# A change to a kernel

A Trainium2 kernel in raw Bass. Each change is traced through the code before it is run; then its result is given, and at the end why.

## The inputs

From the reference program:

~~~python
D_MODEL = 1024
BATCH = 1
SEQ = 512
DEPTH = 2
ATT_HEADS = 8
ATT_KV_GROUPS = 2
ATT_HPG = ATT_HEADS // ATT_KV_GROUPS
HEAD_DIM = 64
D_ATT = ATT_HEADS * HEAD_DIM
D_KV = ATT_KV_GROUPS * HEAD_DIM
N_BRANCH = 3
CMP_LEN = 32
CMP_STRIDE = 16
CMP_HIDDEN = 256
SLC_BLOCK = 64
SLC_TOPN = 16
WINDOW = 512
Q_BLOCK = 128
SEL_FORCE = 1.0e4
REL_BUCKETS = 32
REL_MAX_DIST = 128
GMLP_GROUPS = 4
GMLP_GROUP_DIM = 64
D_GMLP = GMLP_GROUPS * GMLP_GROUP_DIM
GMLP_CHUNK = 128
SSM_HEADS = 4
SSM_HEAD_DIM = 64
D_SSM = SSM_HEADS * SSM_HEAD_DIM
SSM_GROUPS = 2
SSM_STATE = 128
SSM_CONV = 4
SSM_CHUNK = 256
D_XBC = D_SSM + 2 * SSM_GROUPS * SSM_STATE
D_MIX = D_ATT + D_GMLP + D_SSM
D_ATT_IN = D_ATT + 6 * D_KV + ATT_HEADS * N_BRANCH
D_GMLP_IN = 2 * D_GMLP
D_SSM_IN = D_SSM + D_XBC + SSM_HEADS
D_IN = D_ATT_IN + D_GMLP_IN + D_SSM_IN
D_FF = 2816
N_SUB = 3
ALPHA = (2 * DEPTH) ** 0.25
BETA = (8 * DEPTH) ** -0.25
LN_EPS = 1e-5
_first_inputs = first_inputs
D_MIX_2 = D_MODEL
def setup_inputs(seed=0):
    out = dict(first_inputs(seed))
    for name, value in second_inputs(seed + 1).items():
        if name != "x":
            out[name + "_2"] = value
    return out
def setup_inputs(seed=0):
    import zlib
    import numpy as np
    out = dict(_drawn_inputs(seed))
    spreads = {}
    factors = {'dn_norm_g_2': 5.558, 'sc_norm_g_2': 3.063, 'norm2_g_2': 2.956, 'final_norm_g_2': 2.863}
    for name, (base, spread) in spreads.items():
        noise = np.random.default_rng([zlib.crc32(name.encode()), seed]).standard_normal(out[name].shape)
        drawn = base * np.exp(spread * noise) if base else spread * noise
        out[name] = __import__('jax').numpy.asarray(drawn.astype(out[name].dtype))
    for name, factor in factors.items():
        out[name] = (out[name] * factor).astype(out[name].dtype)
    return out
~~~

## The kernel

This version passes the check below. Parts that the changes do not touch are left out, as marked.

~~~python
import math
from collections import namedtuple
from contextlib import ExitStack, contextmanager
import numpy as np
import concourse.bass as bass
from concourse import mybir
F32 = mybir.dt.float32
F32R = mybir.dt.float32r
ALU = mybir.AluOpType
ACT = mybir.ActivationFunctionType
AX = mybir.AxisListType
P = 128
# ... lines 13 to 15 left out
DT = D // P
# ... lines 17 to 22 left out
HEADS, GROUPS, HD = 8, 2, 64
HPG = HEADS // GROUPS
KV = GROUPS * HD
N_BRANCH = 3
# ... lines 27 to 44 left out
DH, DHD, DCONV = 4, 128, 4
# ... lines 46 to 122 left out
    for _ in range(n):
# ... lines 124 to 337 left out
class Ada:
    def __init__(self, M, I, columns, finished):
        self.columns, self.finished = columns, finished
        self.M, self.I, self.pieces = M, I, len(columns) * (DT // ADA_K)
# ... lines 342 to 373 left out
    def places(self):
        at, out = 0, []
        for part, l, s in self.finished:
            out.append((part, l, s, at))
            at += 16 if part == "shift" else 8
        return out, at
    def finish_dve(self, dve, S):
# ... lines 381 to 383 left out
        for part, l, s, at in self.places()[0]:
            shift, scale, gate = (self.sums[:, 24 * s + 8 * w:24 * s + 8 * (w + 1)] for w in range(3))
            bias = [M.columns[:, l, 24 * s + 8 * w:24 * s + 8 * (w + 1)] for w in range(3)]
            first, second = M.mod[:, at:at + 8], M.mod[:, at + 8:at + 16]
# ... lines 388 to 409 left out
    def store(self, sp, S):
        sp.wait_ge(S.mod_copied, 1)
        for part, l, s, at in self.places()[0]:
            w, n = (slice(0, 2), 16) if part == "shift" else (slice(2, 3), 8)
            sp.dma_start(self.M.mod_dram[l, s, w].rearrange("w (d n) -> (w d) n", n=P),
                         self.M.mod_rows[at:at + n, :]).then_inc(S.mod_stored, 16)
# ... lines 416 to 437 left out
        sb = tensors(nc, memory, tag + "_")
# ... lines 439 to 718 left out
        sb = tensors(nc, memory, tag + "_")
# ... lines 720 to 742 left out
def ffn(nc, M, I, tag, w_gate, w_up, w_down, boundary, mine, ahead=None, ada=None, residual=None, hid=None, carried=True):
# ... lines 744 to 746 left out
    with ExitStack() as memory, stage(nc, tag, signals, mine) as (block, S):
        sb, sr = tensors(nc, memory, tag + "_"), rounded(nc, memory, tag + "_")
# ... lines 749 to 790 left out
        if ada:
            @block.gpsimd
            def _(pool):
                for n in range(ada.pieces):
# ... lines 795 to 798 left out
        ada_at = [f * ada.pieces // ada_last for f in range(ada_last + 1)] if ada else None
# ... lines 800 to 930 left out
def load_chunk(sp, M, landed, pieces, c):
    slot = M.raw[:, c % 2].rearrange("p (k n) -> p k n", k=DT)
    for cols, src in pieces[c]:
        sp.dma_start(slot[:, :, cols], src).then_inc(landed[c % 2], 16)
def chunks_ahead(nc, M, tag, pieces):
    first = lambda M: M.raw[:, 0].rearrange("p (k n) -> p k n", k=DT)[:, :, 0:P]
    return Ahead(nc, tag, lambda sp, landed: [load_chunk(sp, M, landed, pieces, c) for c in range(2)], first=first, count=16 * len(pieces[0]))
class Chunks:
    WIDTH = 256
    FIRST = [slice(0, HALF), slice(HALF, DT)]
    def __init__(self, nc, memory, tag, M, pieces, landed):
        self.M, self.pieces, self.landed = M, pieces, landed
        self.raw = M.raw[:].rearrange("p s (k n) -> p s k n", k=DT)
        self.high, self.low = (rounded(nc, memory, tag + "_")(name, 2, DT, self.WIDTH) for name in ("w_high", "w_low"))
        self.width = [max(cols.stop for cols, _ in p) for p in pieces]
        self.landings = [16 * sum(len(pieces[j]) for j in range(c % 2, c + 1, 2)) for c in range(len(pieces))]
    def load_all(self, sp, S, first, ahead):
        for c in range(first, len(self.pieces)):
# ... lines 949 to 952 left out
            load_chunk(sp, self.M, self.landed, self.pieces, c)
        if ahead is not None:
            sp.wait_ge(S.w_split, len(self.pieces) - 1)
# ... lines 956 to 976 left out
def project(nc, M, I, tag, chunks, tiles, others=(), mine=None, ahead=None, dve_steps=None, act_steps=None, residual=None, pe_steps=None,
            banks=8, more="", last_others=(), late_others=(), taps=(), residual_from=1):
    last_tile = [max(n for n, t in enumerate(tiles) if t[0] == c) for c in range(len(chunks))]
    engine_of = [t[3] for t in tiles]
# ... lines 981 to 984 left out
    with ExitStack() as memory, stage(nc, tag, signals, mine) as (block, S):
# ... lines 986 to 1013 left out
        def _(pe):
            for n, (c, cols, i, _, _) in enumerate(tiles):
                if pe_steps and n in pe_steps:
                    pe_steps[n](pe, S)
                if c and tiles[n - 1][0] != c:
# ... lines 1019 to 1035 left out
        def _(act):
            W.first_high(act, S)
            W.round_high(act, S, 1)
            for n, (c, _, i, engine, evacuate) in enumerate(tiles):
# ... lines 1040 to 1048 left out
        def _(dve):
# ... lines 1050 to 1052 left out
            for n, (c, _, i, engine, evacuate) in enumerate(tiles):
# ... lines 1054 to 1074 left out
EARLY, LATE = [0, 12, 4, 5, 1], [9, 10, 11, 2, 3, 6, 7, 8]
# ... lines 1076 to 1078 left out
def mixer1_tiles(A, order):
# ... lines 1080 to 1088 left out
                    tensor=half.tensor, offset=half.offset + parity,
                    ap=[list(half.ap[0]), [2, CMP_LEN // 2], [CMP_STRIDE, N_CMP]]))
            return ins
        return evacuate
    def copy_to(dst):
        return lambda dve, ps, i: dve.tensor_copy(dst, ps[:, 0:dst.shape[-1]])
    def act_tile(dst, a, n):
        return lambda act, ps, i: act.copy(dst[:, i, a:a + n], ps[:, 0:n])
    tiles = [(a // 2, cols(P * (a % 2), P), None, "act", q_tile(a)) for a in range(HPG)]
    tiles += [(2 + j, cols(P * g, P), None, "dve", blocks(j, g)) for j in range(2) for g in range(GROUPS)]
    tiles += [(4, cols(P, KV), None, "act", lambda act, ps, i: act.copy(A.vT[:, 0, :], ps))]
    tiles += [(4, cols(0, P), None, "dve", copy_to(A.ksT[:]))]
    tiles += [(5, cols(P, KV), None, "act", lambda act, ps, i: act.copy(A.vT[:, 1, :], ps))]
    tiles += [(5, cols(0, P), None, "dve", copy_to(A.kwT[:]))]
    tiles += [(6 + half, cols(0, 256), i, "act", act_tile(A.uv, 256 * half, 256))
              for half in range(2) for i in range(TT)]
    tiles += [(8, cols(P * c, P), None, "act", lambda act, ps, i, c=c: act.copy(A.zT[:, c, :], ps)) for c in range(D_SSM // P)]
    tiles += [(9 + c // 2, cols(P * (c % 2), P), None, "dve", copy_to(A.raw[:, c, SCONV - 1:])) for c in range(XT)]
    tiles += [(12, cols(0, n_gates + SH), None, "act", lambda act, ps, i: act.copy(A.gates_dtT, ps[0:n_gates + SH, :]))]
    return [(order.index(c), *rest) for chunk in order for c, *rest in tiles if c == chunk]
def mixer1_project(nc, M, A, I, l, mine, ahead, residual):
    others = [(A.ws[:], I.gmlp_ws[l].rearrange("g t s -> t g s"))]
    others += [(A.cmp_pos[:, j, :], I.cmp_pe[l, j].rearrange("(m r) d -> (r d) m", r=2)) for j in range(2)]
    others += [(A.cmp_w2[:, j, :, g, :], I.cmp_w2[l, j].rearrange("(m p) d -> p m d", p=P))
               for j in range(2) for g in range(GROUPS)]
    others += [(A.cmp_b[HD * j:HD * (j + 1), :], I.cmp_b1[l, j].partition_broadcast(HD)) for j in range(2)]
    others += [(A.d_skip[HD * (h % 2):HD * (h % 2 + 1), h // 2:h // 2 + 1], I.ssm_d[l, h:h + 1].partition_broadcast(HD)) for h in range(SH)]
    others += [(A.norm_g[:], I.ssm_norm_g[l].rearrange("(g p) -> p g", p=P)),
               (A.conv_w[:], I.ssm_conv_w[l].rearrange("j (c p) -> p j c", p=P)),
               (A.conv_b[:], I.ssm_conv_b[l].rearrange("(c p) -> p c", p=P)),
               (A.ws_b[:], I.gmlp_bs[l].rearrange("g p -> p g"))]
    others += [(dst[:], vector[l].partition_broadcast(P)) for dst, vector in (
        (A.dt_bias, I.ssm_dt_bias), (A.a_log, I.ssm_a_log),
        (A.ln_g, I.gmlp_ln_g), (A.ln_b, I.gmlp_ln_b))]
    tiles, n_gates = mixer1_tiles(A, EARLY), HEADS * N_BRANCH
    n_gate = [n for n, t in enumerate(tiles) if t[0] == EARLY.index(12)][0]
    turned = M.ps[:, 7, 0:TT * (n_gates + SH)].rearrange("p (i n) -> p i n", i=TT)
    def turn_gates(pe, S):
        pe.wait_ge(S.act_evacuated, n_gate + 1)
        for i in range(TT):
            mm = pe.transpose(turned[:, i, :], A.gates_dtT[:, i * P:(i + 1) * P], M.ident[0:n_gates + SH, 0:n_gates + SH])
        mm.then_inc(S.gates_turned, 1)
    def gates(act, S):
        act.wait_ge(S.gates_turned, 1)
        act.activation(A.gates[:], turned[:, :, 0:n_gates], ACT.Sigmoid)
        act.copy(A.dt[:], turned[:, :, n_gates:])
    n_values = [min(n for n, t in enumerate(tiles) if t[0] == EARLY.index(c)) for c in (4, 5)]
    by_act = lambda n: sum(t[3] == "act" for t in tiles[:n + 1])
    def turn_values(b):
        def step(pe, S):
            pe.wait_ge(S.act_evacuated, by_act(n_values[b]))
            for i in range(TT):
                mm = pe.transpose(M.ps[:, 2 + b, i * P:(i + 1) * P], A.vT[:, b, i * P:(i + 1) * P], M.ident[:])
            mm.then_inc(S.values_turned, 1)
        return step
    def values(b):
        def step(act, S):
            act.wait_ge(S.values_turned, b + 1)
            act.copy((A.vs, A.vw)[b][:].rearrange("p i n -> p (i n)"), M.ps[:, 2 + b, :])
        return step
    project(nc, M, I, f"proj1_{l}", mixer1_part(I.w_in[l], EARLY), tiles, others=others, mine=mine, ahead=ahead,
            residual=residual, banks=7, more=" gates_turned values_turned",
            pe_steps={n_gate + 2: turn_gates, n_values[0] + 2: turn_values(0), n_values[1] + 2: turn_values(1)},
            act_steps={n_gate + 2: gates, n_values[0] + 2: values(0), n_values[1] + 2: values(1)},
            last_others=[(M.bias[:], M.bias_dram, ahead.landed[2])], residual_from=0)
PAIRS = CMP_LEN // 2
def compression_load(sp, M, landed, cmp_w1, n):
    slot = M.raw[:, n % 2].rearrange("p (m n) -> p m n", m=PAIRS // 2)
    src = cmp_w1[n % 2].rearrange("(m p) n -> p m n", p=P)[:, PAIRS // 2 * (n // 2):PAIRS // 2 * (n // 2 + 1), :]
    sp.dma_start(slot, src).then_inc(landed[n % 2], 16)
def compression_ahead(nc, M, tag, cmp_w1):
    return Ahead(nc, tag, lambda sp, landed: [compression_load(sp, M, landed, cmp_w1, n) for n in range(2)])
PIECES = 4
def dense_plan(tiles, room):
    pieces = []
    for n, t in enumerate(tiles):
        wide = t[2] is None
        step = 2 if wide else 4
        pieces += [((n, k, k + step), step * (0.68 if wide else 0.36)) for k in range(0, DT, step)]
    scale, plan, spent, given, at = sum(cost for _, cost in pieces) / sum(room), [], 0.0, 0.0, 0
    for r in room:
        given += r * scale
        here = []
        while at < len(pieces) and spent + pieces[at][1] / 2 <= given:
            spent += pieces[at][1]
            here.append(pieces[at][0])
            at += 1
        plan.append(here)
    plan[-1] += [piece for piece, _ in pieces[at:]]
    return plan
def mixer1_attend(nc, M, A, I, l, mine, ahead):
# ... lines 1180 to 1186 stand in the diff
    last_tile = [max(n for n, t in enumerate(tiles) if t[0] == c) for c in range(len(chunks))]
    engine_of = [t[3] for t in tiles]
    def evacuated(n):
        return engine_of[:n + 1].count(engine_of[n])
    signals = ("scores biased shifted probs turned first_copied second_copied pv weights weights_turned weights_copied summed mixed norm_chain product act_evacuated dve_evacuated "
               "cleared conv_chain convolved dt_chain dt_size dt_exp dt_plus dt_ln first_high first_split "
               "placed half_used v_gelu v_chain var_ready root_ready sums_col ws_turned" + SPLIT_SIGNALS)
    with ExitStack() as memory, stage(nc, f"attn_{l}", signals, mine) as (block, S):
        sb = tensors(nc, memory, f"attn_{l}_")
        W = Chunks(nc, memory, f"attn_{l}", M, chunks, mine.landed)
        first_tile = [min(n for n, t in enumerate(tiles) if t[0] == c) for c in range(len(chunks))]
        split_count = lambda c: 1 + PIECES * (c - 1)
        turned, top, shift = sb("turned", 2, GROUPS, T), sb("top", 4, GROUPS), sb("shift", 4, GROUPS)
        sums, denom = sb("sums", 4, GROUPS, 2), sb("denom", 4, 2, GROUPS)
        weights = sb("weights", 2, 2, P)
        done = {"act": S.act_evacuated, "dve": S.dve_evacuated}
        tile_of = lambda m: pairs[m // 2]
        keys = lambda m: (tile_of(m)[0] + 1) * P
        prob_rows = sb("probs", 6, T)
        probs = lambda m, g: prob_rows[:, 2 * (m % 3) + g, 0:keys(m)]
        acc = A.silz[:].rearrange("p i n -> p (i n)").rearrange("p (r t) -> p r t", t=T)
        first_silz = min(n for n, t in enumerate(tiles) if t[0] == LATE.index(8))
        last_uv = first_silz - 1
        xbc = A.raw[:, :, SCONV - 1:]
        @block.sync
        def _(sp):
            for c in range(2, len(chunks)):
                if c == 2:
                    sp.wait_ge(S.first_split, DT)
                else:
                    sp.wait_ge(S.w_split, split_count(c - 2))
                load_chunk(sp, M, mine.landed, chunks, c)
            sp.wait_ge(S.w_split, split_count(len(chunks) - 1))
            ahead.load(sp)
            sp.wait_ge(S.half_used, 1)
            for n in range(2, 4):
                compression_load(sp, M, ahead.landed, I.cmp_w1[l], n)
        @block.tensor
        def _(pe):
            def scores(m):
                i, a = tile_of(m)
                kT = (A.ksT, A.kwT)[m % 2]
                if m >= 1:
                    pe.wait_ge(S.biased, m)
                for g in range(GROUPS):
                    rows = slice(HD * g, HD * (g + 1))
                    mm = pe.matmul(M.ps[:, g, 0:keys(m)], A.qT[rows, a, i * P:(i + 1) * P], kT[rows, 0:keys(m)], start=True, stop=True)
                mm.then_inc(S.scores, 1)
            def turn(m):
                i, a = tile_of(m)
                pe.wait_ge(S.probs, m + 1)
                if m >= 1:
                    pe.wait_ge(S.first_copied, m)
                    pe.wait_ge(S.second_copied, m)
                for g in range(GROUPS):
                    for j in range(i + 1):
                        mm = pe.transpose(M.ps[:, 2 + g, j * P:(j + 1) * P], probs(m, g)[:, j * P:(j + 1) * P], M.ident[:])
                    mm.then_inc(S.turned, 1)
            def values(m):
                i, a = tile_of(m)
                p, b = m // 2, m % 2
                v = (A.vs, A.vw)[b]
                pe.wait_ge(S.first_copied, m + 1)
                pe.wait_ge(S.second_copied, m + 1)
                if b == 0 and p >= 2:
                    pe.wait_ge(S.mixed, p - 1)
                for j in range(i + 1):
                    for g in range(GROUPS):
                        mm = pe.matmul(M.ps[HD * g:HD * (g + 1), 4 + p % 2, P * b:P * (b + 1)], v[:, j, HD * g:HD * (g + 1)],
                                       turned[:, b, g, j * P:(j + 1) * P], start=(j == 0), stop=(j == i), skip_group_check=True)
                mm.then_inc(S.pv, 1)
            def turn_weights(p):
                pe.wait_ge(S.weights, p + 1)
                for b in range(2):
                    mm = pe.transpose(M.ps[:, 4 + p % 2, P * (2 + b):P * (3 + b)],
                                      weights[:, p % 2, b, :], M.ident[:])
                mm.then_inc(S.weights_turned, 1)
            def dense(half):
                for n, begin, end in (plan[half] if half < 2 * N else []):
                    c, cols, i, _, _ = tiles[n]
                    if begin == 0 and n and tiles[n - 1][0] != c:
                        pe.wait_ge(S.w_split, split_count(c))
                    if begin == 0 and n >= 2:
                        pe.wait_ge(done[engine_of[n - 2]], evacuated(n - 2))
                    for k in range(begin, end):
                        if n == 0:
                            pe.wait_ge(S.first_split, k + 1)
                        w = W.parts(c, k, cols)
                        if i is None:
                            mm = product(pe, M.ps[:, 6 + n % 2, :], w, (M.h_high[:, k, :], M.h_low[:, k, :]), k == 0, k == DT - 1)
                        else:
                            tokens = slice(i * P, (i + 1) * P)
                            mm = product(pe, M.ps[:, 6 + n % 2, 0:cols.stop - cols.start],
                                         (M.h_high[:, k, tokens], M.h_low[:, k, tokens]), w, k == 0, k == DT - 1)
                    if end == DT:
                        mm.then_inc(S.product, 1)
            def first_compression(pairs):
                if 0 in pairs:
                    last = max(n for n in range(len(tiles)) if n % 2 == 0)
                    pe.wait_ge(done[engine_of[last]], evacuated(last))
                    pe.wait_ge(S.placed, 2)
                    for j in range(2):
                        pe.wait_ge(ahead.landed[j], 16)
                for q in pairs:
                    mm = compression_products(pe, M, A, 0, q)
                if PAIRS // 2 - 1 in pairs:
                    mm.then_inc(S.half_used, 1)
            def sums_col():
                pe.wait_ge(S.biased, 2 * N)
                tri = M.tri[:, 3 * P:]
                pe.matmul(M.ps[:, 0, 0:TT * SH], tri[:, 0:P], A.a[:].rearrange("p i h -> p (i h)"), start=True, stop=False,
                          skip_group_check=True)
                for j in range(TT - 1):
                    n = TT - 1 - j
                    mm = pe.matmul(M.ps[:, 0, SH * (j + 1):SH * TT].rearrange("p (i h) -> p i h", i=n), M.ones[:],
                                   A.a[:, j, :].unsqueeze(1).to_broadcast([P, n, SH]), start=False, stop=(n == 1), skip_group_check=True)
                mm.then_inc(S.sums_col, 1)
            def turn_ws():
# ... lines 1305 to 1313 stand in the diff
                if p < N:
                    scores(2 * p + 1)
                if p == N:
                    first_compression(range(PAIRS // 4, PAIRS // 2))
# ... lines 1318 to 1324 stand in the diff
                    sums_col()
                    turn_ws()
                if p >= 1:
                    values(2 * p - 1)
                    turn_weights(p - 1)
        def evacuate(engine, e, half):
            for n in (ended(half - 1) if 1 <= half <= 2 * N else []):
                if engine_of[n] == engine:
                    e.wait_ge(S.product, n + 1)
                    if n == first_silz:
                        e.wait_ge(S.convolved, XT)
                    tiles[n][4](e, M.ps[:, 6 + n % 2, :], tiles[n][2]).then_inc(done[engine], 1)
        def next_pieces(half):
            due = []
            for c in range(2, len(chunks)):
                begin = half_of[last_tile[c - 2]] + 1
                end = max(begin, start_of[first_tile[c]] - 1)
                due += [(c, q) for q in range(PIECES) if min(begin + q, end) == half]
            return due
        def piece(c, q):
            ks, cols = slice(q * DT // PIECES, (q + 1) * DT // PIECES), slice(0, W.width[c])
            return tuple(w[:, c % 2, ks, cols] for w in (W.high, W.low, W.raw))
        @block.scalar
        def _(act):
            def exps(m):
                p, b = m // 2, m % 2
                act.wait_ge(S.shifted, m + 1)
                for g in range(GROUPS):
                    ins = act.activation(probs(m, g), probs(m, g), ACT.Exp, bias=shift[:, m % 4, g:g + 1],
                                         accum_out=sums[:, p % 4, g, b:b + 1])
                ins.then_inc(S.probs, 1)
            def copy(m):
                act.wait_ge(S.turned, 2 * m + 1)
                if m >= 2:
                    act.wait_ge(S.pv, m - 1)
                act.copy(turned[:, m % 2, 0, 0:keys(m)], M.ps[:, 2, 0:keys(m)]).then_inc(S.first_copied, 1)
            def copy_weights(p):
                act.wait_ge(S.weights_turned, p + 1)
                act.copy(weights[:, p % 2].rearrange("p b n -> p (b n)"), M.ps[:, 4 + p % 2, 2 * P:]).then_inc(S.weights_copied, 1)
            def dense(half):
                evacuate("act", act, half)
                for c, q in next_pieces(half):
                    high, _, raw = piece(c, q)
                    act.wait_ge(S.product, last_tile[c - 2] + 1)
                    act.wait_ge(W.landed[c % 2], W.landings[c])
                    act.copy(high, raw).then_inc(S.w_high, 1)
            act.wait_ge(W.landed[0], W.landings[0])
            for k in range(DT):
                act.copy(W.high[:, 0, k], W.raw[:, 0, k]).then_inc(S.first_high, 1)
            for p in range(N + 1):
                for b in range(2):
                    if p < N:
                        exps(2 * p + b)
                    if p >= 1:
                        copy(2 * p - 2 + b)
                    if p >= 2 and b == 0:
                        copy_weights(p - 2)
                    if p == 0 and b == 0:
                        W.round_high(act, S, 1)
                    if p == 1 and b == 0:
                        act.activation(A.a_neg[:], A.a_log[:], ACT.Exp)
                        act.wait_ge(S.dt_size, 1)
                        act.activation(A.dt_e[:], A.dt_e[:], ACT.Exp, scale=-1.0).then_inc(S.dt_exp, 1)
                    if p == 2 and b == 0:
                        act.wait_ge(S.dt_plus, 1)
                        act.activation(A.dt_ln[:], A.dt_u[:], ACT.Ln).then_inc(S.dt_ln, 1)
                    dense(2 * p + b)
                    if p == N - 2 and b == 1:
                        act.wait_ge(S.act_evacuated, evacuated(last_uv))
                        act.activation(A.uv[:, :, D_GMLP:], A.uv[:, :, D_GMLP:], ACT.Gelu_apprx_tanh).then_inc(S.v_gelu, 1)
                        act.activation(A.uv[:, :, 0:D_GMLP], A.uv[:, :, 0:D_GMLP], ACT.Gelu_apprx_tanh)
                    if p == N - 1 and b == 1:
                        act.wait_ge(S.var_ready, 1)
                        act.activation(A.rstd[:], A.rstd[:], ACT.Sqrt).then_inc(S.root_ready, 1)
                        act.wait_ge(S.convolved, XT)
                    if p == N:
                        for c in ((0, 1), (2, 2 + SG, 3, 3 + SG))[b]:
                            act.activation(xbc[:, c, :], xbc[:, c, :], ACT.Silu, bias=A.conv_b[:, c:c + 1])
            copy_weights(N - 1)
            act.wait_ge(S.act_evacuated, engine_of.count("act"))
            act.activation(A.silz[:], A.silz[:], ACT.Silu)
        @block.vector
        def _(dve):
            def biased(m):
# ... lines 1409 to 1412 left out
                dve.wait_ge(S.scores, m + 1)
# ... lines 1414 to 1426 left out
            def weigh(p):
                i, a = pairs[p]
# ... lines 1429 to 1440 left out
            def combine(p):
                i, a = pairs[p]
# ... lines 1443 to 1448 left out
            def dense(half):
                evacuate("dve", dve, half)
                for c, q in next_pieces(half):
                    high, low, raw = piece(c, q)
                    dve.wait_ge(S.w_high, split_count(c) - PIECES + q + 1)
                    low_part(dve, low, raw, high).then_inc(S.w_split, 1)
# ... lines 1455 to 1509 left out
            for p in range(N + 2):
                for b in range(2):
                    if p == N - 1 and b == 0:
                        statistics()
                    if p == N and b == 0:
# ... lines 1515 to 1517 left out
                    if p < N:
                        biased(2 * p + b)
                    if 1 <= p <= N:
                        copy(2 * p - 2 + b)
                    if 1 <= p <= N and b == 0:
                        weigh(p - 1)
                    if p == N - 1 and b == 0:
                        aggregates()
                    if p == N and b == 0:
# ... lines 1527 to 1547 left out
                    dense(2 * p + b)
                if p >= 2:
                    combine(p - 2)
                if p == N:
# ... lines 1552 to 1561 left out
def mixer1_rest(nc, M, A, I, l, mine, ahead):
# ... lines 1563 to 1567 left out
    with ExitStack() as memory, stage(
            nc, f"rest_{l}", "spatial gated local_turned local_high local_low half_used "
            "pre_ready hidden h_turned h_copied keys_ready keys_copied x_turned x_copied rows clamped decay cb weighted "
            "y_ready y_read y_gated squared sums_ready var_ready root_ready recip_ready roots_turned ssd_ready ssd_high scores added "
# ... lines 1572 to 1596 left out
        def _(pe):
# ... lines 1598 to 1629 left out
            def scores(i):
                if i:
                    pe.wait_ge(S.added, i)
                else:
                    pe.wait_ge(S.keys_copied, 1)
                    pe.wait_ge(S.local_low, 2)
                for a in range(HPG):
                    for g in range(GROUPS):
                        rows = slice(HD * g, HD * (g + 1))
                        mm = pe.matmul(M.ps[:, (3, 1)[g], N_CMP * a:N_CMP * (a + 1)],
                                       A.qT[rows, a, i * P:(i + 1) * P], kcT[rows, :], start=True, stop=True)
                mm.then_inc(S.scores, 1)
# ... lines 1642 to 1718 left out
            scores(0)
# ... lines 1720 to 1722 left out
            scores(1)
# ... lines 1724 to 1727 left out
            scores(2)
# ... lines 1729 to 1732 left out
            scores(3)
# ... lines 1734 to 1749 left out
        def _(act):
            def decays(g, k):
                at, n = starts[k], T - k * P
                for h in range(hpg * g, hpg * (g + 1)):
                    col = SH * k + h
                    act.wait_ge(S.rows, h + 1)
                    bank, out = M.ps[:, 4 + h % 2, k * P:T], decay[:, h, at:at + n]
# ... lines 1757 to 1759 left out
                for h in range(hpg * g, hpg * (g + 1)):
                    act.wait_ge(S.clamped, hpg * (TT * g + k) + h % hpg + 1)
                    act.activation(decay[:, h, at:at + P], decay[:, h, at:at + P], ACT.Exp, scale=-1.0).then_inc(S.decay, 1)
# ... lines 1763 to 1814 left out
        def _(dve):
            link = chain(dve, S.chain)
            spread = lambda ap: ap.unsqueeze(2).to_broadcast([P, HEADS, N_CMP])
            def weigh(g, k):
                n, w, at = TT * g + k, T - k * P, starts[k]
                heads = decay[:, hpg * g:hpg * (g + 1), at:at + w]
# ... lines 1821 to 1824 left out
            def probabilities(i):
                s, d = score_c[:, i], denom_c[:, i, :]
                dve.wait_ge(S.scores, i + 1)
# ... lines 1828 to 1967 left out
        sb, sr = tensors(nc, memory, tag + "_"), rounded(nc, memory, tag + "_")
# ... lines 1969 to 2085 left out
def mixer2_project(nc, M, A, I, l, mine, ahead):
# ... lines 2087 to 2092 left out
    tiles = [(u // 2, cols(P * (u % 2), P), None, ("act", "dve")[u % 2], copy(("act", "dve")[u % 2], A.raw[:, u, DCONV - 1:]))
             for u in range(U)]
    tiles += [(6, cols(0, 2 * DH), None, "dve", lambda dve, ps, i: dve.tensor_copy(A.baT[0:2 * DH], ps[0:2 * DH, :]))]
    tiles += [(7 + half, cols(0, 256), i, "act", silu(half)) for half in range(2) for i in range(TT)]
# ... lines 2097 to 2213 left out
    project(nc, M, I, f"proj2_{l}", mixer2_chunks(I.w_in_2[l]), tiles, taps=taps, others=others, late_others=late_others, mine=mine, ahead=ahead,
# ... lines 2215 to 2224 left out
def mixer2_delta(nc, M, A, I, l, mine, ahead):
# ... lines 2226 to 2230 left out
    with ExitStack() as memory, stage(nc, f"delta_{l}", "sums chain gains gain_exp g_rows diff decay rows_exp q_scaled kk qk "
# ... lines 2232 to 2268 left out
        def _(pe):
            def dense(*numbers):
                for n in numbers:
                    e = sequence[n]
                    if n >= 2:
                        pe.wait_ge(done(sequence[n - 2]), evacuated(sequence[n - 2]))
                    if n == 1:
                        pe.wait_ge(S.gains, 1)
                    if e >= GATED:
                        pe.wait_ge(S.squared, e - GATED + 1)
                        for i in range(TT):
                            mm = pe.matmul(tile_bank(n)[:, i:i + 1], A.sq[:, i * P:(i + 1) * P], M.ones[:, 0:1], start=True, stop=True)
                    else:
                        pe.wait_ge(S.w_split, e + 1)
                        for k in range(DT):
                            mm = product(pe, tile_bank(n), (w_high[:, e % 2, k, :], w_low[:, e % 2, k, :]),
                                         (M.h_high[:, k, :], M.h_low[:, k, :]), k == 0, k == DT - 1)
                    mm.then_inc(S.product, 1)
# ... lines 2287 to 2293 left out
            for i in range(TT):
# ... lines 2295 to 2322 left out
                dense(i)
# ... lines 2324 to 2365 left out
            for u in range(UNITS + 1):
                if u < UNITS:
                    first_product(u)
                if u % 2 and 4 + u // 2 < final:
                    dense(4 + u // 2)
# ... lines 2371 to 2376 left out
            dense(final)
# ... lines 2378 to 2802 left out
~~~

## The check

Each version is built for the chip and then run in the instruction-level simulator with its race detector on. The run must end, and the outputs must be finite and agree with the reference within bounds. A version can fail by a data race, a semaphore race, a deadlock, NaN or inf, wrong values, a read of memory that it has not written, or a refusal by the build. The simulator fills memory that was never written with NaN and refuses most reads of bytes that still belong to an earlier tile. The race detector takes semaphore waits and drains, with what follows from them, as order. Queue order serves between TensorE's matmuls and transposes, except in the row-tile case below; on another engine it does not order a compute instruction's write after an earlier compute instruction's read, whatever the distance. It also counts as data races, when nothing orders them, two engines on one PSUM bank and 32-partition quadrant, reads included; two matmuls from different row tiles of one tiling mode into one bank and quadrant; and two Pool instructions in which different Q7 cores both read or both write the same 16 partitions, the cores being counted from each operand's start partition. A wait on an engine's compute instruction covers its earlier compute instructions. Most reads of SBUF or PSUM bytes last written under another tensor's name are refused, padding included.

## Change 1, to the kernel above

~~~diff
--- before.py
+++ after.py
@@ -1180,7 +1180,7 @@
     chunks, tiles = mixer1_part(I.w_in[l], LATE), mixer1_tiles(A, LATE)
     pairs = [(i, a) for i in range(TT) for a in range(HPG)]
     N = len(pairs)
-    plan = dense_plan(tiles, [10.0 - 1.2 * (i + 1) for i, _ in pairs for b in range(2)])
+    plan = dense_plan(tiles, [room for i, _ in pairs for room in (20.0 - 2.4 * (i + 1), 0.0)])
     half_of = {n: half for half, here in enumerate(plan) for n, _, end in here if end == DT}
     start_of = {n: half for half, here in enumerate(plan) for n, begin, _ in here if begin == 0}
     ended = lambda half: [n for n, _, end in plan[half] if end == DT]
@@ -1305,9 +1305,8 @@
                 for g in range(GG):
                     mm = pe.transpose(M.ps[:, 1, g * P:(g + 1) * P], A.ws[:, g, :], M.ident[:])
                 mm.then_inc(S.ws_turned, 1)
+            scores(0)
             for p in range(N + 1):
-                if p < N:
-                    scores(2 * p)
                 if p >= 1:
                     turn(2 * p - 2)
                 dense(2 * p)
@@ -1318,7 +1317,8 @@
                 if p >= 1:
                     values(2 * p - 2)
                     turn(2 * p - 1)
-                dense(2 * p + 1)
+                if p + 1 < N:
+                    scores(2 * p + 2)
                 if p == N - 1:
                     first_compression(range(PAIRS // 4))
                 if p == N:
~~~

### Trace

1. Hunks in order.
 - Plan: rooms become `20.0 - 2.4*(i+1)` on even halves and 0.0 on odd ones. This moves pieces, and with them `half_of`, `start_of` and `ended`.
 - PE loop: `scores(0)` is hoisted; `scores(2p)` at the top of each trip goes (banks 0 and 1, `S.scores`, `S.biased`).
 - PE loop tail: `dense(2p+1)` goes (banks 6 and 7, `S.product`); `scores(2p+2)` is added for p+1 < N.

2. Are pieces lost on odd halves? With room 0, `given` does not move, and the `while` has just stopped on the same test, so nothing is placed. At half 30 `given` is the total, and the last piece needs only total minus half its cost, so it is placed there. `plan[-1] +=` adds nothing to half 31. No product is dropped.

3. Scores order. Calls run 0, 1, 2, ..., 31 once each. `scores(2)` now comes in p=0 and waits `biased >= 2`; DVE's `biased(1)` needs `scores >= 2`, given by `scores(1)` just before. At p=15 no extra call is made. Banks 0 and 1 stay guarded by `biased`. The column sums at p=N still wait `biased >= 2N`.

4. Plan in numbers. LATE tiles: chunks 9 to 11 give 6 wide tiles (0..5), chunks 2 and 3 give 4 wide (6..9), chunks 6 and 7 give 8 narrow (10..17, all "act"), chunk 8 gives 2 wide. DT is 8: a wide tile is 4 pieces of 1.36, a narrow one 2 of 1.44. Cost is 12*5.44 + 8*2.88 = 88.32. Room is 4*(17.6+15.2+12.8+10.4) = 224; scale 0.394286. Even halves get 6.94, 5.99, 5.05 and 4.10 by group.

5. First trips. Half 0 reaches 6.94: pieces with midpoints 0.68 to 6.12, which is tile 0 and one piece of tile 1. Half 2 reaches 13.88: tile 1 ends, tile 2 begins and waits for tile 0, evacuated in half 1. For two wide tiles, n-2 ending and n beginning in one half would take 1.36 + 5.44 + 1.36 = 8.16, more than the budget with its rounding in this range.

6. Weight pieces. Chunk 2: tile 1 ends in half 2, tile 4 starts in half 6, so its pieces fall in halves 3, 4, 5, 5. Chunk 3: tile 3 ends in half 6, tile 6 starts in half 8 (midpoint 33.32 <= 33.75), so all four fall in half 7. ACT's half 7 first needs `turn(5)`, which PE issues after `dense(6)` and before `dense(8)`. This closes.

7. Middle trips, narrow tiles, midpoints 54.4 + 1.44k + 0.72. Half 16 reaches 56.78: tile 9 ends, tile 10 runs whole. Half 18 reaches 61.83: k=2, 3, 4, so tile 11 whole and tile 12's first piece. Half 20 reaches (70.4+60.8+38.4)*0.394286 = 66.87: k=5 (62.32), 6, 7 and 8 (66.64). So half 20 holds the end of tile 12, all of tile 13 and the beginning of tile 14.

8. Can tile 14 begin? `if begin == 0 and n >= 2: pe.wait_ge(done[engine_of[n - 2]], evacuated(n - 2))` needs ACT's evacuation of tile 12. `evacuate` serves `ended(half - 1)`, so tile 12 is served in ACT's half 21, p=10, b=1.

9. What stands before that on ACT? The trip runs `exps(21)`, then `copy(19)`, then `dense(21)`. `copy(19)` has `act.wait_ge(S.turned, 2 * m + 1)`, 39. Each `turn(m)` increments twice, so `turn(0)` to `turn(18)` give 38; 39 comes from `turn(19)`. PE issues `turn(2 * p - 1)` = `turn(19)` after `dense(20)`, in the same trip p=10. PE sits inside `dense(20)` at tile 14, and ACT sits before `dense(21)`. Neither can go on, since each engine runs its own stream in order and syncs by semaphores, as the Trainium skill's "The Big Picture" states.

10. Does another increment free it? `done["act"]` is raised only in `evacuate` here, one per tile, and the threshold counts tile 12 itself. `S.turned` is raised only in `turn`. The cycle holds on every schedule. The DVE count cannot help, as tile 12 is an "act" tile. The margin of the placement, 66.64 against 66.87, is well above float error.

11. Weighing. Scores reordering and weight pieces close. The doubled even half lets a tile wait on another that ended in the same half, and its evacuation lies behind a turn that PE has yet to issue. No earlier fault shows in trips 0 to 9. The forecast is a hang in trip p=10.

Verdict before the run: it deadlocks (chance of passing: 3 in 100).

### Result

The version deadlocked.

~~~text
DeadlockException: Deadlock detected!
simulate(): machine quiescent with 41 timeline(s) still parked — deadlock:
  core 0 I-3672: parked on SemWait { wait: SyncWait { sync_type: semaphore, id: 254, ant_name: Some("attn_0_w_split"), wait_mode: sem_ge_imm, wait_value: Some(25), wait_reg: None }, receive_overhead_ns: 0 }
  core 0 I-4355: parked on SemWait { wait: SyncWait { sync_type: semaphore, id: 231, ant_name: Some("attn_0_act_evacuated"), wait_mode: sem_ge_imm, wait_value: Some(3), wait_reg: None }, receive_overhead_ns: 29 }
~~~

## Trying a fix

Steps 7 to 9 already found this fault. `attn_0_act_evacuated` at 3 is PE's wait, before tile 14, for tile 12, the third "act" tile. `attn_0_w_split` at 25 is `split_count(7)`, the sync engine's wait before `ahead.load`, held up behind that cycle.

~~~diff
--- before.py
+++ after.py
@@ -1170,5 +1170,7 @@
         given += r * scale
         here = []
-        while at < len(pieces) and spent + pieces[at][1] / 2 <= given:
+        while r and at < len(pieces) and spent + pieces[at][1] / 2 <= given:
+            if any(n == pieces[at][0][0] - 2 and end == DT for n, _, end in here):
+                break
             spent += pieces[at][1]
             here.append(pieces[at][0])
~~~

Half 20 now stops before tile 14. The test on `r` keeps the deferred piece out of half 21, which PE no longer runs; half 22 takes tiles 14 and 15 whole. Tile 12 is evacuated in half 21, and half 31 stays empty. The remaining risk is hidden: tile 18 ends in half 28, so ACT waits for `convolved` in half 29, before `v_gelu`. If the left-out convolution ends after `statistics()`, that hangs; earlier trips are likelier. Chance of passing: 77 in 100.

The patched version passed the check.

The run confirms that the version passes with tile 14 postponed to half 22; it was not run on a chip. The patch cures the fault: the new `break` separates the end of tile n-2 from the start of tile n, wide tiles included, and `r` was not tried alone. Given up is tile 14's early start in half 20. The forecast's hang over `convolved` rested on left-out lines and did not occur.

## Why change 1 failed

The rule comes from the kernel's waits. PE may start tile n only after tile n-2 is evacuated, and `evacuate` serves `ended(half - 1)`, one half later. So one half must not hold both the end of tile n-2 and the start of tile n. Before the change each half had half the room: at most 3.47, against the 6.8 between those midpoints for wide tiles, and 2.52 in half 20, against 4.32 for narrow ones. A chip would hang too: by the Trainium skill's page on debugging hangs, an unsatisfiable set of semaphore waits is a usual cause of a hang.

The trace in hindsight. Steps 7 to 9 decided it.

Step 5 is false in "more than the budget with its rounding": six wide pieces span midpoints of 6.8, below 6.94, so they could fit. What saves halves 0 to 6 is alignment: each takes exactly five pieces. The patched version no longer depends on that alignment.

Step 7's "Half 18 reaches 61.83" should be 61.82 (156.8 * 0.394286); the pieces placed do not change.

Step 9 argues from `copy(19)`, whose wait indeed cannot pass. `exps(21)` stands before it and likely blocks already, since `scores(21)` also follows `dense(20)`; the `shifted` increment is in left-out lines. The cycle holds either way.

To carry over. When a static plan packs more work into fewer slots of one engine's stream, check for each tile whether the buffer it reuses is released by another engine only after something that stream issues later than the slot.
